# A change to a kernel

A Trainium2 kernel in raw Bass. Each change is traced through the code before it is run; then its result is given, and at the end why.

## The inputs

From the reference program:

~~~python
D_MODEL = 1024
BATCH = 1
SEQ = 256
DEPTH = 2
GRID_W = 64
CTX_LEN = 256
N_EVEN = (DEPTH + 1) // 2
N_ODD = DEPTH // 2
N_MOD = 6
NORM_EPS = 1e-6
ROPE_BASE = 10000.0
Q_BLOCK = 128
NEG_INF = -1e30
A_GROUPS = 4
A_GROUP_DIM = 128
A_WIDTH = A_GROUPS * A_GROUP_DIM
CHUNK = 128
B_HEADS = 4
B_HEAD_DIM = 64
B_WIDTH = B_HEADS * 2 * B_HEAD_DIM
EVEN_IN = 2 * A_WIDTH + 3 * B_WIDTH
C_HEADS = 8
C_HEAD_DIM = 64
C_WIDTH = C_HEADS * C_HEAD_DIM
WIN_H = 8
WIN_W = 16
D_HEADS = 4
D_NOPE = 64
D_ROPE = 32
D_VDIM = 128
Q_LORA = 256
KV_LORA = 128
D_WIDTH = D_HEADS * D_VDIM
ODD_IN = 3 * C_WIDTH + Q_LORA + KV_LORA + D_ROPE
MIX_WIDTH = A_WIDTH + B_WIDTH
D_FF = 2816
N_EXPERTS = 8
TOP_K = 2
D_FF_EXPERT = 3584
kernel_name = 'hybrid_diffusion_trunk'
~~~

The reference program's inputs, by name, type and shape:

~~~text
x: float32 [1, 256, 1024]
c: float32 [1, 1024]
ctx: float32 [1, 256, 1024]
c_ctx: float32 [1024]
w_mod: float32 [2, 1024, 6144]
b_mod: float32 [2, 6144]
norm_g: float32 [2, 4, 1024]
ev_w_in: float32 [1, 1024, 2560]
ev_w_out: float32 [1, 1024, 1024]
sgu_w: float32 [1, 4, 128, 128]
sgu_b: float32 [1, 4, 128]
sgu_g: float32 [1, 512]
diff_lq1: float32 [1, 64]
diff_lk1: float32 [1, 64]
diff_lq2: float32 [1, 64]
diff_lk2: float32 [1, 64]
diff_subln_g: float32 [1, 128]
ffn_w1: float32 [1, 1024, 2816]
ffn_w3: float32 [1, 1024, 2816]
ffn_w2: float32 [1, 2816, 1024]
od_w_in: float32 [1, 1024, 1952]
od_w_out: float32 [1, 1024, 1024]
na_rpb: float32 [1, 8, 15, 31]
mla_gq: float32 [1, 256]
mla_w_uq: float32 [1, 256, 384]
mla_gkv: float32 [1, 128]
mla_w_ukv: float32 [1, 128, 768]
router_w: float32 [1, 1024, 8]
moe_w1: float32 [1, 8, 1024, 3584]
moe_w3: float32 [1, 8, 1024, 3584]
moe_w2: float32 [1, 8, 3584, 1024]
~~~

## The kernel

This version passes the check below. Parts that the changes do not touch are left out, as marked.

~~~python
import math
import numpy as np
import concourse.bass as bass
from concourse import mybir
from contextlib import ExitStack
F32 = mybir.dt.float32
F32R = mybir.dt.float32r
I32 = mybir.dt.int32
U32 = mybir.dt.uint32
ALU = mybir.AluOpType
ACT = mybir.ActivationFunctionType
AX = mybir.AxisListType.X
P = 128
D = 1024
KT = D // P
CTX = 256
TOK = 512
# ... lines 18 to 27 left out
OD_IN = 1952
FF = 2816
FT = FF // P
NE = 8
FFE = 3584
JE = FFE // 512
UNIT = 2048
NRAW = 6
NSPLIT = 2
NSP_E = 3
# ... lines 38 to 44 stand in the diff
    i = np.arange(P)
# ... lines 46 to 56 left out
    start = np.clip(q - WIN_W // 2, 0, GRID - WIN_W)
# ... lines 58 to 63 stand in the diff
        inv = (1.0 / (np.float32(10000.0) ** (np.arange(n, dtype=np.float32) / np.float32(n)))).astype(np.float32)
# ... lines 65 to 72 left out
    return c, tab.reshape(P, 4 * SEQ)
# ... lines 74 to 106 stand in the diff
    for j in range(1, JE):
        order += [("a", j), ("b", j), ("d", j - 1)]
    return order + [("d", JE - 1)]
ORDER = expert_order()
NU = 2 * len(ORDER)
def trunk(nc, w, out):
    ctx = ExitStack()
    with ctx:
        def sb(name, shape, dt=F32):
            return ctx.enter_context(nc.sbuf_tensor(name, shape, dt))
        sems = {}
        def S(name):
            if name not in sems:
                sems[name] = ctx.enter_context(nc.semaphore(name))
            return sems[name]
        RAW = sb("raw_weights", [P, NRAW, UNIT])
        SPH = sb("split_high", [P, NSPLIT, UNIT], F32R)
        SPL = sb("split_low", [P, NSPLIT, UNIT], F32R)
        X = sb("residual", [P, KT, TOK])
        HH = sb("h_high", [P, KT, TOK], F32R)
        HL = sb("h_low", [P, KT, TOK], F32R)
        Y = sb("y", [P, KT, TOK])
        CON = sb("constants", [P, C_ALL])
        TAB = sb("angles", [P, 4, SEQ])
        IDR = sb("ident_r", [P, P], F32R)
# ... lines 132 to 137 stand in the diff
        OVS = ExitStack()
        OV = OVS.enter_context(nc.sbuf_tensor("overlay", [P, 12288], F32))
# ... lines 140 to 145 left out
        PS = [ctx.enter_context(nc.psum_tensor(f"bank{i}", [P, 512], F32)) for i in range(8)]
        ident, ones = CON[:, C_ID:C_ID + P], CON[:, C_ONE:C_ONE + P]
# ... lines 148 to 157 left out
        PB = Y[:, 0:4, :]
# ... lines 159 to 163 left out
        G = ov(0, FT * 512, FT, 512)
# ... lines 165 to 171 left out
        UNITS = weight_units(w)
# ... lines 173 to 182 stand in the diff
            elif kind == "latent":
                latent_at = r
                release.append(("mla_full", 12))
            else:
# ... lines 187 to 194 stand in the diff
            g = u % NSP_E
            if g < NSPLIT:
                return SPH[:, g, :], SPL[:, g, :]
# ... lines 198 to 202 left out
        def norm(name, nt, src, width, dim, ready, scratch=(SQ, RS)):
# ... lines 204 to 208 left out
        N = {
            "n0": norm("n0", KT, xs(0), TOK, D, ("x_in", lambda t: t + 1)),
            "n1": norm("n1", KT, ys(0), TOK, D, ("y_evac0", lambda t: t + 1)),
            "n2": norm("n2", KT, xs(0), TOK, D, ("n1_res", lambda t: t + 1)),
            "n3": norm("n3", KT, ys(0), TOK, D, ("ffn_evac", lambda t: KT)),
            "n4": norm("n4", KT, xs(0), TOK, D, ("n3_res", lambda t: t + 1)),
# ... lines 215 to 226 left out
        for i, name in enumerate(NORMS):
            N[name]["tiles_before"], N[name]["index"] = tiles, i
# ... lines 229 to 250 stand in the diff
            ins.then_inc(S("vector_step"), 1)
            dve.wait_ge(S("vector_step"), own_steps[0])
        def dve_rstd(dve, n):
            dve.wait_ge(*norm_root(n["name"]))
# ... lines 255 to 258 left out
        def dve_modulate(dve, n, c0, full=False):
            nt, wd = n["nt"], n["width"]
# ... lines 261 to 263 left out
                dve.tensor_tensor(TMP[:, t % 2, :wd], n["src"](t), RS[:, :wd], ALU.mult)\
# ... lines 265 to 274 left out
        def act_modulate(act, n, l, which, c0, full=False):
            a, sh = mod_vectors(l, which)
            nt, wd = n["nt"], n["width"]
# ... lines 278 to 289 left out
        def dve_residual(dve, n, l, which, c0):
            gg = VEC[:, l, 2 * which + 1]
            nt, wd = n["nt"], n["width"]
            def tmp(t):
                dve.tensor_tensor(TMP[:, t % 2, :wd], n["src"](t), RS[:, :wd], ALU.mult)\
# ... lines 295 to 307 left out
        def act_split(act, s):
            r = split_at[s]
            act.wait_ge(S(f"raw{r % NRAW}"), need[r])
            if s >= NSPLIT:
                act.wait_ge(*unit_used(s - NSPLIT))
            act.activation(SPH[:, s % NSPLIT, :], raw_of(r), ACT.Copy).then_inc(S("split_high_done"), 1)
        def dve_split(dve, s):
# ... lines 315 to 330 stand in the diff
            for j in range(2):
                if free[j] is not None:
                    pe.wait_ge(*free[j])
                parts = 1 if kind == "f" else 2
                for q in range(parts):
                    for k in range(KT):
                        if hready is not None and j == 0 and q == 0:
                            pe.wait_ge(S(hready), k + 1)
                        if kind == "f":
                            a = slice(256 * k + offs[j], 256 * k + offs[j] + P)
                            m = three(pe, banks[j][:, :TOK - c0], hi[:, a], lo[:, a], HH[:, k, c0:TOK],
                                      HL[:, k, c0:TOK], k == 0, k == KT - 1)
                        else:
                            tt = 2 * j + q
                            a, b = slice(P * tt, P * tt + P), slice(256 * k, 256 * k + 256)
                            m = three(pe, banks[j][:, 256 * q:256 * q + 256], HH[:, k, a], HL[:, k, a],
                                      hi[:, b], lo[:, b], k == 0, k == KT - 1)
# ... lines 348 to 371 stand in the diff
            return dve.scalar_tensor_tensor(VEC[:, l, which], MOD[:, l, m:m + 8, :], plus_one, g, ALU.add, ALU.mult)
        att0 = []
# ... lines 374 to 396 left out
        def pe_attention(pe, a, units, between=None):
            for i in range(len(units) + 2):
                if i < len(units):
                    u = units[i]
                    if i >= 2:
                        pe.wait_ge(S(f"exp{a}"), i - 1)
                    for m in range(len(u["q"])):
                        last = pe.matmul(PS[2 * (i % 2) + m][:, :P * u["nk"]], u["q"][m], u["k"][m],
                                         start=True, stop=True)
                    last.then_inc(S(f"scores{a}"), 1)
                if between is not None:
                    between(i)
                if 1 <= i <= len(units):
                    u = units[i - 1]
                    pe.wait_ge(S(f"prob{a}"), i)
                    if i >= 2:
                        pe.wait_ge(S(f"pt{a}"), i - 1)
                    for kt in range(u["nk"]):
                        last = pe.transpose(PS[4][:, P * kt:P * kt + P], PB[:, 2 * ((i - 1) % 2), P * kt:P * kt + P],
                                            ident)
                    last.then_inc(S(f"ptrans{a}"), 1)
                if i >= 2:
                    u = units[i - 2]
                    pe.wait_ge(S(f"pt{a}"), i - 1)
                    if i >= 3:
                        pe.wait_ge(S(f"o_evac{a}"), i - 2)
                    for kt in range(u["nk"]):
                        last = pe.matmul(PS[5][u["o"], :P], u["v"][kt], PT[:, i % 2, P * kt:P * kt + P],
                                         start=(kt == 0), stop=(kt == u["nk"] - 1))
                    last.then_inc(S(f"o{a}"), 1)
        def act_attention(act, a, units):
            for i in range(len(units) + 2):
                if i < len(units):
# ... lines 430 to 434 left out
                    for m in range(len(u["q"])):
                        src = PB[:, 2 * (i % 2), :n] if u["bias"] else PS[2 * (i % 2) + m][:, :n]
# ... lines 437 to 519 left out
        def dve_rope(dve, l):
            for i, (x, r, c, s) in enumerate(ropes(l)):
# ... lines 522 to 529 left out
                dve.tensor_tensor(x, t1, t2, ALU.add).then_inc(S(f"roped{l}"), 1)
        block = ctx.enter_context(nc.Block())
        @block.sync
        def _(sp):
            sp.dma_start(CON[:, :], w["consts"]).then_inc(S("consts_in"), 16)
# ... lines 535 to 544 left out
            sp.dma_start(OV[V_SUB:V_SUB + 1, P:2 * P], w["diff_subln_g"]).then_inc(S("rows_in"), 16)
# ... lines 546 to 552 stand in the diff
                        dst = dst.rearrange("p (k n) -> p k n", k=shape[0])
                    sp.dma_start(dst, src).then_inc(S(f"raw{r % NRAW}"), 16)
            def expert_load(b, e, u):
                kind, j = ORDER[u // 2]
                i = u % 2
                if kind == "d":
                    src = w["moe_w2"][0][e].rearrange("(k p) n -> p k n", p=P)[:, 4 * j + 2 * i:4 * j + 2 * i + 2, :]
                    dst = RAW[:, u % NRAW, :].rearrange("p (k n) -> p k n", k=2)
                else:
                    m = w["moe_w1" if kind == "a" else "moe_w3"][0][e].rearrange("(k p) n -> p k n", p=P)
                    src = m[:, 4 * i:4 * i + 4, 512 * j:512 * j + 512]
                    dst = RAW[:, u % NRAW, :].rearrange("p (k n) -> p k n", k=4)
                sp.dma_start(dst, src).then_inc(S(f"eraw{u % NRAW}"), 16)
            def experts(b):
                g0 = b * NE * NU
                for u in range(NRAW):
                    if b == 0:
                        sem, v = release[len(UNITS) - NRAW + (u - len(UNITS)) % NRAW]
# ... lines 571 to 583 left out
            for r in range(len(UNITS)):
                if r >= NRAW:
                    sem, v = release[r - NRAW]
# ... lines 587 to 598 left out
        def _(pool):
            pool.dma_start(Y[:, 0:4, :].rearrange("p (t f) n -> p t (f n)", t=2),
                           w["ctx"][0].rearrange("(t p) d -> p t d", p=P)).then_inc(S("tokens_in"), 16)
            pool.dma_start(Y[:, 4:8, :].rearrange("p (t f) n -> p t (f n)", t=2),
                           w["x"][0].rearrange("(t p) d -> p t d", p=P)).then_inc(S("tokens_in"), 16)
            for i, k in enumerate(("diff_lq1", "diff_lk1", "diff_lq2", "diff_lk2")):
# ... lines 605 to 612 stand in the diff
                if i >= 2:
# ... lines 614 to 626 left out
                pool.tensor_tensor(b, b, neg, ALU.add).then_inc(S("bias_ready"), 1)
        @block.scalar
        def _(act):
            act.wait_ge(S("consts_in"), 16)
            act.activation(IDR[:, :], ident, ACT.Copy).then_inc(S("ident_r"), 1)
# ... lines 632 to 650 stand in the diff
                    elif s < 4:
# ... lines 652 to 654 left out
                    elif s < 8:
                        act.activation(QK[:, 2 * (s - 4) + j, :], b[:, :], ACT.Copy).then_inc(S("ev_evac"), 1)
# ... lines 657 to 664 left out
            for g in range(4):
# ... lines 666 to 672 stand in the diff
                    act.wait_ge(S("squares_used"), N[f"sub{h - 2}"]["tiles_before"] + 1)
                act_squares(act, n)
                act_root(act, n)
# ... lines 676 to 715 stand in the diff
            act_squares(act, N["n3"])
            act_root(act, N["n3"])
# ... lines 718 to 728 stand in the diff
                    elif s < 4:
                        act.activation(KC[:, 2 * (s - 2) + j, :], b[:, :], ACT.Copy).then_inc(S("od_evac"), 1)
# ... lines 731 to 734 left out
                    elif s == 6:
                        act.activation(CQ[:, j, :], b[:, :SEQ], ACT.Copy).then_inc(S("od_evac"), 1)
                    elif j == 0:
                        act.activation(CKV, b[:, :], ACT.Copy).then_inc(S("od_evac"), 1)
# ... lines 739 to 745 left out
            for i in range(12):
                act.wait_ge(S("mla_full"), i + 1)
                b = PS[i % 2]
                if i < 4:
                    act.activation(QD[0:96, i, :], b[0:96, :SEQ], ACT.Copy).then_inc(S("mla_evac"), 1)
                elif i < 8:
# ... lines 752 to 765 stand in the diff
            act_squares(act, N["n6"])
            act_root(act, N["n6"])
            act_modulate(act, N["n6"], 1, 1, 256, full=True)
            for i in range(4):
                act.wait_ge(S("htok_full"), i + 1)
                t, f = i // 2, i % 2
                act.activation(HTH[:, t, 512 * f:512 * f + 512], PS[i][:, :], ACT.Copy).then_inc(S("htok_high"), 1)
            act.wait_ge(S("top_diff"), 1)
            act.activation(RT[:, 64:66], RT[:, 66:68], ACT.Exp).then_inc(S("top_exp"), 1)
            def experts(b):
                g0 = b * NE * NU
                for i in range(4):
                    act.wait_ge(S("pt_full"), 4 * b + i + 1)
                    act.activation(MPT[:, 2 * i:2 * i + 2, :], PS[i][:, :].rearrange("p (e n) -> p e n", e=2),
                                   ACT.Copy).then_inc(S("mpt_done"), 1)
# ... lines 781 to 789 left out
                with act.Fori(0, NE) as e:
                    for i, (kind, j) in enumerate(ORDER):
# ... lines 792 to 798 left out
                        kind, j = ORDER[i - 1]
# ... lines 800 to 810 left out
                    for c in range(2):
                        act.wait_ge(S("yg"), e * 2 + (2 * NE * b + c + 1))
                        act.activation(YEH[:, 512 * c:512 * c + 512],
                                       YG[:, 2 * c:2 * c + 2, :].rearrange("p a n -> p a n") if False else
                                       YG[:, 2 * c:2 * c + 2, :], ACT.Copy).then_inc(S("ye_high"), 1)
# ... lines 816 to 821 left out
            for i in range(4):
                act.wait_ge(S("out_full"), i + 1)
                act.activation(OUTT[:, i // 2, 512 * (i % 2):512 * (i % 2) + 512], PS[i][:, :], ACT.Copy)\
# ... lines 825 to 830 stand in the diff
            dve.tensor_copy(BM[:, :], PS[0][:, 0:96]).then_inc(S("cols_done"), 1)
# ... lines 832 to 845 left out
            for f in range(KT):
                dve.wait_ge(S("x_full"), f + 1)
# ... lines 848 to 862 stand in the diff
                        last = dve.bn_stats(Y[:, 5, 8 * t:8 * t + 6], SV[:, t, :])
# ... lines 864 to 869 left out
                if s == 5:
                    dve.wait_ge(S("sgu_std"), 1)
                    link(dve, dve.reciprocal(SM[:, 40:44], SM[:, 36:40]))
                    for t in range(TT):
# ... lines 874 to 888 stand in the diff
                if g >= 2:
                    dve.wait_ge(S("sgu_out"), g - 1)
                bias = SBB[:, P * g:P * g + P].rearrange("p (o n) -> p o n", o=1).to_broadcast([P, TT, P])
# ... lines 892 to 897 left out
                dve.wait_ge(S("sgu_high"), g + 1)
# ... lines 899 to 905 stand in the diff
                dve.scalar_tensor_tensor(OUN[:, h, :], OUN[:, h, :], SM[:, 24:25], n["rs"], ALU.mult, ALU.mult)\
                   .then_inc(S("sub_out"), 1)
            for h in range(4):
# ... lines 909 to 948 stand in the diff
            dve_rstd(dve, N["n3"])
            dve.wait_ge(S("ffn_evac"), 8)
            dve_residual(dve, N["n3"], 0, 1, 0)
# ... lines 952 to 959 stand in the diff
                for t in range(tiles):
# ... lines 961 to 970 stand in the diff
# ... lines 971 to 982 left out
            dve.wait_ge(S("direct_used"), len(direct_at))
# ... lines 984 to 1023 left out
            def experts(b):
# ... lines 1025 to 1048 left out
                with dve.Fori(0, NE) as e:
                    for i, (kind, j) in enumerate(ORDER):
# ... lines 1051 to 1057 left out
                        kind, j = ORDER[i - 1]
# ... lines 1059 to 1096 left out
        def _(pe):
            pe.wait_ge(S("consts_in"), 16)
            pe.wait_ge(S("rows_in"), 8 * 16)
            pe.transpose(PS[0][:, 0:96], OV[0:96, 0:P], CON[0:96, C_ID:C_ID + 96]).then_inc(S("cols_full"), 1)
# ... lines 1101 to 1104 left out
            for f in range(KT):
                if f >= 2:
                    pe.wait_ge(S("x_in"), f - 1)
                for t in range(TT):
                    c = f * P
                    src = Y[:, 2 * t:2 * t + 2, :].rearrange("p f n -> p (f n)")[:, c:c + P]
                    last = pe.transpose(PS[f % 2][:, P * t:P * t + P], src, ident)
                last.then_inc(S("x_full"), 1)
            pe.wait_ge(S("raw0"), need[0])
# ... lines 1114 to 1131 stand in the diff
            pe.wait_ge(S("ev_evac"), 20)
            for g in range(4):
# ... lines 1134 to 1137 left out
                                     start=True, stop=True)
# ... lines 1139 to 1170 stand in the diff
                    k = 2 * d + r
                    pe.wait_ge(S("gk_low"), k + 1)
                    for m in range(8):
                        a = slice(D * r + P * m, D * r + P * m + P)
                        last = three(pe, PS[m][:, :], hi[:, a], lo[:, a], HH[:, k % 4, :], HL[:, k % 4, :],
                                     k == 0, k == FT - 1)
                    last.then_inc(S("gk_used"), 1)
            pe.wait_ge(S("ffn_evac"), 8)
# ... lines 1179 to 1192 stand in the diff
            for i in range(12):
                if i == 0:
                    pe.wait_ge(S("latent"), 1)
                if i == 4:
                    pe.wait_ge(S("latent"), 2)
# ... lines 1198 to 1213 left out
# ... lines 1214 to 1224 stand in the diff
            r = direct_at[-1]
            pe.wait_ge(S(f"raw{r % NRAW}"), need[r])
            rw = raw_of(r)[:, 0:64].rearrange("p (k n) -> p k n", k=KT)
            pe.wait_ge(S("n6_h"), KT)
# ... lines 1229 to 1232 left out
            last.then_inc(S("direct_used"), 1)
# ... lines 1234 to 1250 left out
            def experts(b):
# ... lines 1252 to 1283 left out
                def up(e, i, xkind, j):
# ... lines 1285 to 1297 left out
                def turn(e, j):
# ... lines 1299 to 1302 left out
                    for k in range(4):
                        src = g[:, k // 2, P * (k % 2):P * (k % 2) + P]
                        last = pe.transpose(PS[6][:, P * k:P * k + P], src, ident)
                    last.then_inc(S("gt_full"), 1)
                def down(e, i, j):
# ... lines 1308 to 1361 left out
            for i in range(4):
                pe.wait_ge(S("n7_res"), 4 * (i % 2) + 4)
                for k in range(4):
                    src = X[:, 4 * (i % 2) + k, CTX + P * (i // 2):CTX + P * (i // 2) + P]
# ... lines 1366 to 1386 left out
~~~

## The check

Each version is built for the chip and then run in the instruction-level simulator with its race detector on. The run must end, and the outputs must be finite and agree with the reference within bounds. A version can fail by a data race, a semaphore race, a deadlock, NaN or inf, wrong values, a read of memory that it has not written, or a refusal by the build. The simulator fills memory that was never written with NaN and refuses most reads of bytes that still belong to an earlier tile.

## Change 1, to the kernel above

~~~diff
--- before.py
+++ after.py
@@ -38,7 +38,8 @@
 CAP = 128
 LAM_INIT = 0.8 - 0.6 * math.exp(-0.3 * 0)
 C_ID, C_ONE, C_R0, C_R1, C_TRI, C_IOTA, C_MASK, C_NEG = 0, 128, 256, 384, 480, 608, 736, 800
-C_ALL = 864
+C_SEL = 864
+C_ALL = 896
 V_NG, V_C, V_GQ, V_GKV, V_SUB, V_SG, V_ALL = 0, 64, 80, 82, 83, 84, 88
 def constants():
     c = np.zeros((P, C_ALL), np.float32)
@@ -58,6 +59,8 @@
     inside = (k[None, :] >= start[:, None]) & (k[None, :] < start[:, None] + WIN_W)
     c[:, C_MASK:C_MASK + GRID] = inside
     c[:, C_NEG:C_NEG + GRID] = np.where(inside, 0.0, -1e30)
+    for r in range(64):
+        c[r, C_SEL + 2 * (r % 16) + (r // 16) % 2] = 1.0
     t = np.arange(SEQ)
     def angles(dim):
         n = dim // 4
@@ -74,33 +77,28 @@
 def weight_units(w):
     def cols(m, c0, n=256):
         return [(0, (KT, n), m.rearrange("(k p) n -> p k n", p=P)[:, :, c0:c0 + n])]
-    def mod(l, m):
-        return "direct", cols(w["w_mod"][l], 256 * m)
-    units = [("direct", [(0, (4, P), w["sgu_w"][0].rearrange("g p q -> p g q"))])]
-    units += [mod(0, m) for m in range(8)]
+    def mods(l, m0, m1):
+        return [("split", f"mod{l}", cols(w["w_mod"][l], 256 * m)) for m in range(m0, m1)]
+    units = [("direct", "sgu", [(0, (4, P), w["sgu_w"][0].rearrange("g p q -> p g q"))])]
+    units += mods(0, 0, 8)
     for s in range(10):
-        units.append(("split", cols(w["ev_w_in"][0], 256 * s)))
-        if s < 8:
-            units += [mod(0, 8 + 2 * s), mod(0, 9 + 2 * s)]
-    units += [mod(1, m) for m in range(24)]
-    units += [("split", cols(w["ev_w_out"][0], 256 * s)) for s in range(4)]
+        units.append(("split", "ev", cols(w["ev_w_in"][0], 256 * s)))
+        units += mods(0, 8 + 2 * s, min(10 + 2 * s, 24))
+    units += [("split", "evo", cols(w["ev_w_out"][0], 256 * s)) for s in range(4)]
     for s in range(FT // 2):
-        units += [("split", cols(w["ffn_w1"][0], 256 * s)), ("split", cols(w["ffn_w3"][0], 256 * s))]
+        units += [("split", "up", cols(w["ffn_w1"][0], 256 * s)), ("split", "up", cols(w["ffn_w3"][0], 256 * s))]
+        units += mods(1, s, min(s + 1, 8))
     down = w["ffn_w2"][0].rearrange("(k p) n -> p k n", p=P)
-    units += [("split", [(0, (2, D), down[:, 2 * s:2 * s + 2, :])]) for s in range(FT // 2)]
+    units += [("split", "down", [(0, (2, D), down[:, 2 * s:2 * s + 2, :])]) for s in range(FT // 2)]
     od = w["od_w_in"][0]
-    units += [("split", cols(od, 256 * s)) for s in range(7)]
-    units.append(("split", cols(od, OD_IN - 256)))
-    units.append(("latent", [(0, (2, 384), w["mla_w_uq"][0].rearrange("(k p) n -> p k n", p=P)),
-                             (768, (768,), w["mla_w_ukv"][0])]))
-    units += [("split", cols(w["od_w_out"][0], 256 * s)) for s in range(4)]
-    units.append(("direct", [(0, (KT, NE), w["router_w"][0].rearrange("(k p) n -> p k n", p=P))]))
+    for s in range(8):
+        units.append(("split", "od", cols(od, min(256 * s, OD_IN - 256))))
+        units += mods(1, 8 + 2 * s, 10 + 2 * s)
+    units.append(("latent", "latent", [(0, (2, 384), w["mla_w_uq"][0].rearrange("(k p) n -> p k n", p=P)),
+                                       (768, (768,), w["mla_w_ukv"][0])]))
+    units += [("split", "odo", cols(w["od_w_out"][0], 256 * s)) for s in range(4)]
+    units.append(("direct", "router", [(0, (KT, NE), w["router_w"][0].rearrange("(k p) n -> p k n", p=P))]))
     return units
-S_EV, S_EVO = 0, 10
-S_UP, S_DOWN = S_EVO + 4, S_EVO + 4 + FT
-S_OD = S_DOWN + FT // 2
-S_ODO = S_OD + 8
-S_END = S_ODO + 4
 NORMS = ["n0", "sub0", "sub1", "sub2", "sub3", "n1", "n2", "n3", "n4", "cq", "ckv", "n5", "n6", "n7"]
 def expert_order():
     order = [("a", 0), ("b", 0)]
@@ -132,6 +130,9 @@
         BM = sb("b_mod_cols", [P, 96])
         VC = sb("vector_cols", [P, V_ALL])
         SC = sb("silu_c", [P, KT, 2])
+        SCR = sb("silu_c_halves", [P, 4 * KT + P], F32R)
+        MROW = sb("mod_row_buffers", [4, 2, 512])
+        MT = sb("mod_tiles", [64, 2, P])
         MOD = sb("modulation", [P, 2, 48, 2])
         VEC = sb("affine", [P, 2, 4, KT, 2])
         SM = sb("small", [P, 64])
@@ -173,10 +174,15 @@
         need, count = [], [0] * NRAW
         release, ns, nd = [], 0, 0
         split_at, direct_at = [], []
-        for r, (kind, parts) in enumerate(UNITS):
+        of = {}
+        full_after = []
+        for r, (kind, stage, parts) in enumerate(UNITS):
             count[r % NRAW] += 16 * len(parts)
             need.append(count[r % NRAW])
             if kind == "split":
+                of.setdefault(stage, []).append(ns)
+                full_after.append((full_after[-1] if ns else 0)
+                                  + (0 if stage == "down" else 1 if stage[:3] == "mod" else 2))
                 ns += 1
                 split_at.append(r)
                 release.append(("split_low_done", ns))
@@ -187,8 +193,16 @@
                 nd += 1
                 direct_at.append(r)
                 release.append(("direct_used", nd))
-        assert ns == S_END
-        raw_base = list(count)
+        stage_of = [UNITS[r][1] for r in split_at]
+        def run(stage):
+            s, last, out_, i = of[stage][0], of[stage][-1], [], 0
+            while s <= last or (s < ns and stage_of[s][:3] == "mod"):
+                mod = stage_of[s][:3] == "mod"
+                out_.append((s, None if mod else i))
+                i += not mod
+                s += 1
+            return out_
+        mod_index = {s: i for i, s in enumerate(of["mod0"] + of["mod1"])}
         def raw_of(r):
             return RAW[:, r % NRAW, :]
         def esplit(u):
@@ -229,22 +243,25 @@
             tiles += N[name]["nt"]
         def norm_root(name):
             return S("norm_root"), N[name]["index"] + 1
+        def act_square(act, n, t):
+            act.wait_ge(S(n["ready"][0]), n["ready"][1](t))
+            if t >= 2:
+                act.wait_ge(S("squares_used"), n["tiles_before"] + t - 1)
+            act.activation(n["sq"][:, t % 2, :n["width"]], n["src"](t), ACT.Square).then_inc(S("squares"), 1)
         def act_squares(act, n):
             for t in range(n["nt"]):
-                act.wait_ge(S(n["ready"][0]), n["ready"][1](t))
-                if t >= 2:
-                    act.wait_ge(S("squares_used"), n["tiles_before"] + t - 1)
-                act.activation(n["sq"][:, t % 2, :n["width"]], n["src"](t), ACT.Square)\
-                   .then_inc(S("squares"), 1)
+                act_square(act, n, t)
         def act_root(act, n):
             act.wait_ge(S("squares_used"), n["tiles_before"] + n["nt"])
             act.activation(n["rs"][:, :n["width"]], PS[6][:, :n["width"]], ACT.Sqrt,
                            bias=SM[:, 0:1], scale=1.0 / n["dim"]).then_inc(S("norm_root"), 1)
+        def pe_sum(pe, n, t):
+            pe.wait_ge(S("squares"), n["tiles_before"] + t + 1)
+            pe.matmul(PS[6][:, :n["width"]], ones, n["sq"][:, t % 2, :n["width"]],
+                      start=(t == 0), stop=(t == n["nt"] - 1)).then_inc(S("squares_used"), 1)
         def pe_sums(pe, n):
             for t in range(n["nt"]):
-                pe.wait_ge(S("squares"), n["tiles_before"] + t + 1)
-                pe.matmul(PS[6][:, :n["width"]], ones, n["sq"][:, t % 2, :n["width"]],
-                          start=(t == 0), stop=(t == n["nt"] - 1)).then_inc(S("squares_used"), 1)
+                pe_sum(pe, n, t)
         own_steps = [0]
         def link(dve, ins):
             own_steps[0] += 1
@@ -315,16 +332,23 @@
             dve.wait_ge(S("split_high_done"), s + 1)
             dve.tensor_tensor(SPL[:, s % NSPLIT, :], raw_of(split_at[s]), SPH[:, s % NSPLIT, :].bitcast(F32),
                               ALU.subtract).then_inc(S("split_low_done"), 1)
+        def upto(eng, one):
+            at = [0]
+            def to(s):
+                while at[0] <= min(s, ns - 1):
+                    one(eng, at[0])
+                    at[0] += 1
+            return to
         def three(pe, ps, wh, wl, xh, xl, first, last):
             pe.matmul(ps, wh, xh, start=first, stop=False)
             pe.matmul(ps, wh, xl, start=False, stop=False)
             return pe.matmul(ps, wl, xh, start=False, stop=last)
         def bank_full(s, j):
-            return S("bank_full"), 2 * (s if s < S_DOWN else s - FT // 2) + j + 1
+            return S("bank_full"), full_after[s] - 1 + j
         def unit_used(s):
-            if S_DOWN <= s < S_OD:
-                return S("gk_used"), 2 * (s - S_DOWN) + 2
-            return bank_full(s, 1)
+            if s in of["down"]:
+                return S("gk_used"), 2 * of["down"].index(s) + 2
+            return S("bank_full"), full_after[s]
         def gemm_unit(pe, s, kind, c0, banks, free, hready=None, offs=(0, 128)):
             hi, lo = SPH[:, s % NSPLIT, :], SPL[:, s % NSPLIT, :]
             pe.wait_ge(S("split_low_done"), s + 1)
@@ -348,24 +372,44 @@
                 if j == 0:
                     m.then_inc(S("bank_full"), 1)
             m.then_inc(S("bank_full"), 1)
-        def mod_unit(pe, d, l, m):
-            r = direct_at[d]
-            pe.wait_ge(S(f"raw{r % NRAW}"), need[r])
-            for j in range(2):
-                c = 96 * l + 4 * m + 2 * j
-                for k in range(KT):
-                    a = 256 * k + 128 * j
-                    last = pe.matmul(PS[7][:, c:c + 2], raw_of(r)[:, a:a + P], SC[:, k, :],
-                                     start=(k == 0), stop=(k == KT - 1))
-            last.then_inc(S("direct_used"), 1)
-        def dve_mod(dve, step, l, m0, m1):
-            n = m1 - m0
-            dve.tensor_tensor(MOD[:, l, m0:m1, :],
-                              PS[7][:, 96 * l + 2 * m0:96 * l + 2 * m1].rearrange("p (m v) -> p m v", v=2),
-                              BM[:, 48 * l + m0:48 * l + m1].rearrange("p (m o) -> p m o", o=1)
-                              .to_broadcast([P, n, 2]),
-                              ALU.add).then_inc(S("mod_evac"), 1)
-            dve.wait_ge(S("mod_evac"), step)
+        def pe_mod(pe, s):
+            i = mod_index[s]
+            if i % 2 == 0 and i >= 2:
+                pe.wait_ge(S("mod_rows"), i // 2)
+            pe.wait_ge(S("split_low_done"), s + 1)
+            o = PS[7][:, 256 * (i % 2):256 * (i % 2) + 256]
+            for k in range(KT):
+                for half in (SPH, SPL):
+                    last = pe.matmul(o, SCR[:, 4 * k:4 * k + P], half[:, s % NSPLIT, 256 * k:256 * k + 256],
+                                     start=(k == 0 and half is SPH), stop=(k == KT - 1 and half is SPL))
+            last.then_inc(S("bank_full"), 1)
+        def act_mod(act, s):
+            i = mod_index[s]
+            if i % 2 == 0:
+                return
+            n = i // 2
+            act.wait_ge(*unit_used(s))
+            if n >= 2:
+                act.wait_ge(S("mod_moved"), 64 * (n - 1))
+            act.activation(MROW[:, n % 2, :], PS[7][0:4, :], ACT.Copy).then_inc(S("mod_rows"), 1)
+        def pool_mod(pool, n):
+            pool.wait_ge(S("mod_rows"), n + 1)
+            if n >= 8 and n % 4 == 0:
+                pool.wait_ge(S("mod_full"), n // 4 - 1)
+            for r in range(4):
+                pool.dma_start(MT[16 * r + 4 * (n % 4):16 * r + 4 * (n % 4) + 4, (n // 4) % 2, :],
+                               MROW[r:r + 1, n % 2, :].rearrange("r (m c) -> r m c", m=4)).then_inc(S("mod_moved"), 16)
+        def pe_mod_third(pe, t):
+            pe.wait_ge(S("mod_moved"), 64 * 4 * (t + 1))
+            pe.matmul(PS[6][:, 0:32], MT[0:64, t % 2, :], CON[0:64, C_SEL:C_SEL + 32],
+                      start=True, stop=True).then_inc(S("mod_full"), 1)
+        def dve_mod_third(dve, t):
+            l, m0 = t // 3, 16 * (t % 3)
+            dve.wait_ge(S("mod_full"), t + 1)
+            dve.tensor_tensor(MOD[:, l, m0:m0 + 16, :], PS[6][:, 0:32].rearrange("p (m v) -> p m v", v=2),
+                              BM[:, 48 * l + m0:48 * l + m0 + 16].rearrange("p (m o) -> p m o", o=1)
+                              .to_broadcast([P, 16, 2]), ALU.add).then_inc(S("mod_evac"), 1)
+            dve.wait_ge(S("mod_evac"), t + 1)
         def dve_affine(dve, l, which, plus_one, m):
             g = VC[:, V_NG + 8 * (4 * l + which):V_NG + 8 * (4 * l + which) + 8]\
                 .rearrange("p (m o) -> p m o", o=1).to_broadcast([P, KT, 2])
@@ -546,7 +590,7 @@
             sp.dma_start(OV[V_SG:V_SG + 4, P:2 * P], w["sgu_g"][0].rearrange("(m p) -> m p", p=P))\
               .then_inc(S("rows_in"), 16)
             def load(r):
-                for off, shape, src in UNITS[r][1]:
+                for off, shape, src in UNITS[r][2]:
                     n = int(np.prod(shape))
                     dst = raw_of(r)[:, off:off + n]
                     if len(shape) == 2:
@@ -605,8 +649,12 @@
                 pool.dma_start(OV[:, 256 + 64 * i:320 + 64 * i], bass.AP(w[k].tensor, 0, [[0, P], [1, 64]]))\
                     .then_inc(S("lambda_in"), 16)
             pool.dma_start(TAB[:, :, :].rearrange("p a b -> p (a b)"), w["angles"]).then_inc(S("angles_in"), 16)
+            for n in range(4):
+                pool_mod(pool, n)
             pool.wait_ge(S("x_in"), KT)
             pool.dma_start(SBB, bass.AP(w["sgu_b"].tensor, 0, [[0, P], [1, 512]])).then_inc(S("sgu_b_in"), 16)
+            for n in range(4, 24):
+                pool_mod(pool, n)
             pool.wait_ge(S("n4_hl"), KT)
             for i in range(NB_):
                 h, qb = att1[i]["bias"]
@@ -632,19 +680,29 @@
             act.wait_ge(S("cols_done"), 2)
             act.activation(SC[:, :, 0], VC[:, V_C:V_C + 8], ACT.Silu)
             act.activation(SC[:, :, 1], VC[:, V_C + 8:V_C + 16], ACT.Silu).then_inc(S("silu_c"), 1)
+            act.wait_ge(S("silu_c"), 1)
+            act.wait_ge(S("halves_clear"), 1)
+            act.activation(SCR[:, 0:4 * KT].rearrange("p (k c) -> p k c", c=4)[:, :, 0:2], SC[:, :, :], ACT.Copy)\
+               .then_inc(S("silu_high"), 1)
+            to = upto(act, act_split)
+            to(0)
             act.wait_ge(S("lam_dots"), 1)
             act.activation(SM[:, 4:6], SM[:, 2:4], ACT.Exp).then_inc(S("lam_exp"), 1)
-            act_split(act, S_EV)
             act.wait_ge(S("eps"), 1)
-            act_squares(act, N["n0"])
+            for s in range(8):
+                to(s + 1)
+                act_mod(act, s)
+                act_square(act, N["n0"], s)
             act_root(act, N["n0"])
             act.wait_ge(S("affine"), 1)
             act_modulate(act, N["n0"], 0, 0, 0)
-            for s in range(10):
-                if s + 1 < 10:
-                    act_split(act, S_EV + s + 1)
+            for g, s in run("ev"):
+                to(g + 1)
+                if s is None:
+                    act_mod(act, g)
+                    continue
                 for j in range(2):
-                    act.wait_ge(*bank_full(S_EV + s, j))
+                    act.wait_ge(*bank_full(g, j))
                     b = PS[j]
                     if s < 2:
                         act.activation(U[:, 2 * s + j, :], b[:, :], ACT.Gelu_apprx_tanh).then_inc(S("ev_evac"), 1)
@@ -666,7 +724,6 @@
                 act.wait_ge(S("sgu_out"), g + 1)
                 act.activation(HH[:, g, :], U[:, g, :], ACT.Copy).then_inc(S("sgu_high"), 1)
             act_attention(act, 0, att0)
-            act_split(act, S_EVO)
             for h in range(4):
                 n = N[f"sub{h}"]
                 if h >= 2:
@@ -676,40 +733,38 @@
             for h in range(4):
                 act.wait_ge(S("sub_out"), h + 1)
                 act.activation(HH[:, 4 + h, :], OUN[:, h, :], ACT.Copy).then_inc(S("sub_high"), 1)
-            for s in range(4):
-                if s + 1 < 4:
-                    act_split(act, S_EVO + s + 1)
+            for g, s in run("evo"):
+                to(g + 1)
                 for j in range(2):
-                    act.wait_ge(*bank_full(S_EVO + s, j))
+                    act.wait_ge(*bank_full(g, j))
                     act.activation(Y[:, 2 * s + j, :], PS[j][:, :], ACT.Copy).then_inc(S("y_evac0"), 1)
-            act_split(act, S_UP)
             act_squares(act, N["n1"])
             act_root(act, N["n1"])
             act_squares(act, N["n2"])
             act_root(act, N["n2"])
             act_modulate(act, N["n2"], 0, 1, 0)
-            for s in range(FT):
-                if s + 1 < FT:
-                    act_split(act, S_UP + s + 1)
+            for g, s in run("up"):
+                to(g + 1)
+                if s is None:
+                    act_mod(act, g)
+                    continue
                 if s % 2 == 0:
                     p = s // 2
                     for j in range(2):
-                        act.wait_ge(*bank_full(S_UP + s, j))
+                        act.wait_ge(*bank_full(g, j))
                         if p >= 2:
                             act.wait_ge(S("g_done"), 2 * (p - 2) + j + 1)
-                        act.activation(Y[:, 2 * (p % 2) + j, :], PS[4 * (p % 2) + j][:, :], ACT.Silu)\
+                        act.activation(Y[:, 2 * (p % 2) + j, :], PS[(4 * p + j) % 6][:, :], ACT.Silu)\
                            .then_inc(S("silu_done"), 1)
-            act_split(act, S_DOWN)
             for k in range(FT):
                 act.wait_ge(S("g_done"), k + 1)
                 if k == 0:
-                    act.wait_ge(*unit_used(S_DOWN - 1))
+                    act.wait_ge(*unit_used(of["up"][-1]))
                 if k >= 4:
                     act.wait_ge(S("gk_used"), k - 3)
                 act.activation(HH[:, k % 4, :], G[:, k, :], ACT.Copy).then_inc(S("gk_high"), 1)
-                if k % 2 == 1 and k // 2 + 1 < FT // 2:
-                    act_split(act, S_DOWN + k // 2 + 1)
-            act_split(act, S_OD)
+                if k % 2 == 1:
+                    to(of["down"][k // 2] + 1)
             act.wait_ge(S("gk_used"), FT)
             for m in range(4):
                 act.activation(Y[:, m, :], PS[m][:, :], ACT.Copy).then_inc(S("ffn_evac"), 1)
@@ -718,11 +773,13 @@
             act_squares(act, N["n4"])
             act_root(act, N["n4"])
             act_modulate(act, N["n4"], 1, 0, 0)
-            for s in range(8):
-                if s + 1 < 8:
-                    act_split(act, S_OD + s + 1)
+            for g, s in run("od"):
+                to(g + 1)
+                if s is None:
+                    act_mod(act, g)
+                    continue
                 for j in range(2):
-                    act.wait_ge(*bank_full(S_OD + s, j))
+                    act.wait_ge(*bank_full(g, j))
                     b = PS[j]
                     if s < 2:
                         act.activation(QC[:, 2 * s + j, :], b[:, :SEQ], ACT.Copy).then_inc(S("od_evac"), 1)
@@ -752,14 +809,12 @@
                     act.activation(KD[0:64, i - 4, :], b[0:64, :], ACT.Copy).then_inc(S("mla_evac"), 1)
                 else:
                     act.activation(VD[:, i - 8, :], b[:, :], ACT.Copy).then_inc(S("mla_evac"), 1)
-            act.wait_ge(*unit_used(S_ODO - 1))
+            act.wait_ge(*unit_used(of["odo"][0] - 1))
             act_attention(act, 1, att1)
-            act_split(act, S_ODO)
-            for s in range(4):
-                if s + 1 < 4:
-                    act_split(act, S_ODO + s + 1)
+            for g, s in run("odo"):
+                to(g + 1)
                 for j in range(2):
-                    act.wait_ge(*bank_full(S_ODO + s, j))
+                    act.wait_ge(*bank_full(g, j))
                     act.activation(Y[:, 2 * s + j, 256:512], PS[j][:, :SEQ], ACT.Copy).then_inc(S("y_evac1"), 1)
             act_squares(act, N["n5"])
             act_root(act, N["n5"])
@@ -825,6 +880,7 @@
                    .then_inc(S("out_ready"), 1)
         @block.vector
         def _(dve):
+            dve.memset(SCR[:, :].bitcast(F32), 0.0).then_inc(S("halves_clear"), 1)
             link(dve, dve.memset(SM[:, :], 0.0))
             dve.memset(SM[:, 0:1], EPS).then_inc(S("eps"), 1)
             dve.wait_ge(S("cols_full"), 2)
@@ -848,15 +904,20 @@
                 dve.tensor_copy(X[:, f, :], PS[f % 2][:, :]).then_inc(S("x_in"), 1)
             dve.wait_ge(S("direct_used"), 1)
             dve.tensor_copy(WST, PS[2][:, :]).then_inc(S("wst"), 1)
-            dve_split(dve, S_EV)
-            dve.wait_ge(S("direct_used"), 9)
-            dve_mod(dve, 1, 0, 0, 16)
+            dve.wait_ge(S("silu_high"), 1)
+            scr = SCR[:, 0:4 * KT].rearrange("p (k c) -> p k c", c=4)
+            dve.tensor_tensor(scr[:, :, 2:4], SC[:, :, :], scr[:, :, 0:2].bitcast(F32), ALU.subtract)\
+               .then_inc(S("silu_low"), 1)
+            to = upto(dve, dve_split)
+            to(8)
+            dve_mod_third(dve, 0)
             dve_affine(dve, 0, 0, 1.0, 8).then_inc(S("affine"), 1)
             dve_rstd(dve, N["n0"])
             dve_modulate(dve, N["n0"], 0)
-            for s in range(10):
-                if s + 1 < 10:
-                    dve_split(dve, S_EV + s + 1)
+            for g, s in run("ev"):
+                to(g + 1)
+                if s == 6:
+                    dve_mod_third(dve, 1)
                 if s == 4:
                     dve.wait_ge(S("ev_evac"), 8)
                     for t in range(TT):
@@ -874,15 +935,14 @@
                         last = dve.tensor_scalar(SV[:, t, :], SV[:, t, :], Y[:, 5, 64 + 2 * t:65 + 2 * t],
                                                  SM[:, 40 + t:41 + t], ALU.subtract, ALU.mult)
                     last.then_inc(S("sgu_v"), 1)
-            dve.wait_ge(S("direct_used"), 25)
-            dve_mod(dve, 2, 0, 16, 48)
+            dve_mod_third(dve, 2)
             dve_affine(dve, 0, 1, 0.0, 16)
             dve_affine(dve, 0, 2, 1.0, 32)
             dve_affine(dve, 0, 3, 0.0, 40).then_inc(S("affine"), 1)
             dve.wait_ge(S("angles_in"), 16)
             dve_rope(dve, 0)
             dve.wait_ge(S("sgu_b_in"), 16)
-            dve.wait_ge(*unit_used(S_EV + 9))
+            dve.wait_ge(*unit_used(of["ev"][-1]))
             for g in range(4):
                 t1 = Y[:, 4 + g % 2, :]
                 dve.wait_ge(S("sgu_full"), g + 1)
@@ -899,7 +959,6 @@
                 dve.tensor_tensor(HL[:, g, :], U[:, g, :], HH[:, g, :].bitcast(F32), ALU.subtract)\
                    .then_inc(S("mix0"), 1)
             dve_attention(dve, 0, att0)
-            dve_split(dve, S_EVO)
             for h in range(4):
                 n = N[f"sub{h}"]
                 dve_rstd(dve, n)
@@ -909,40 +968,31 @@
                 dve.wait_ge(S("sub_high"), h + 1)
                 dve.tensor_tensor(HL[:, 4 + h, :], OUN[:, h, :], HH[:, 4 + h, :].bitcast(F32), ALU.subtract)\
                    .then_inc(S("mix0"), 1)
-            dve.wait_ge(S("direct_used"), 49)
-            dve_mod(dve, 3, 1, 0, 48)
-            dve_affine(dve, 1, 0, 1.0, 8)
-            dve_affine(dve, 1, 1, 0.0, 16)
-            dve_affine(dve, 1, 2, 1.0, 32)
-            dve_affine(dve, 1, 3, 0.0, 40).then_inc(S("affine"), 1)
-            dve.wait_ge(S("affine"), 3)
-            for s in range(3):
-                dve_split(dve, S_EVO + s + 1)
-            dve_split(dve, S_UP)
+            to(of["evo"][-1] + 1)
             dve_rstd(dve, N["n1"])
             dve_residual(dve, N["n1"], 0, 0, 0)
             dve.wait_ge(S("n1_res"), KT)
             dve_rstd(dve, N["n2"])
             dve_modulate(dve, N["n2"], 0)
-            for s in range(FT):
-                if s + 1 < FT:
-                    dve_split(dve, S_UP + s + 1)
-                if s % 2 == 1:
+            for g, s in run("up"):
+                to(g + 1)
+                if s is not None and s % 2 == 1:
                     p = s // 2
                     for j in range(2):
-                        dve.wait_ge(*bank_full(S_UP + s, j))
+                        dve.wait_ge(*bank_full(g, j))
                         dve.wait_ge(S("silu_done"), 2 * p + j + 1)
-                        dve.tensor_tensor(G[:, 2 * p + j, :], PS[4 * (p % 2) + 2 + j][:, :],
+                        dve.tensor_tensor(G[:, 2 * p + j, :], PS[(4 * p + 2 + j) % 6][:, :],
                                           Y[:, 2 * (p % 2) + j, :], ALU.mult).then_inc(S("g_done"), 1)
-            dve_split(dve, S_DOWN)
+                if s == 19:
+                    dve_mod_third(dve, 3)
+                    dve_affine(dve, 1, 0, 1.0, 8).then_inc(S("affine"), 1)
             dve.wait_ge(S("g_done"), FT)
             for k in range(FT):
                 dve.wait_ge(S("gk_high"), k + 1)
                 dve.tensor_tensor(HL[:, k % 4, :], G[:, k, :], HH[:, k % 4, :].bitcast(F32), ALU.subtract)\
                    .then_inc(S("gk_low"), 1)
-                if k % 2 == 1 and k // 2 + 1 < FT // 2:
-                    dve_split(dve, S_DOWN + k // 2 + 1)
-            dve_split(dve, S_OD)
+                if k % 2 == 1:
+                    to(of["down"][k // 2] + 1)
             dve.wait_ge(S("gk_used"), FT)
             for m in range(4, 8):
                 dve.tensor_copy(Y[:, m, :], PS[m][:, :]).then_inc(S("ffn_evac"), 1)
@@ -952,8 +1002,10 @@
             dve.wait_ge(S("n3_res"), KT)
             dve_rstd(dve, N["n4"])
             dve_modulate(dve, N["n4"], 0)
-            for s in range(7):
-                dve_split(dve, S_OD + s + 1)
+            for g, s in run("od"):
+                to(g + 1)
+                if s == 6:
+                    dve_mod_third(dve, 4)
             for name, gain, tiles in (("cq", V_GQ, 2), ("ckv", V_GKV, 1)):
                 n = N[name]
                 dve_rstd(dve, n)
@@ -961,10 +1013,14 @@
                     last = dve.scalar_tensor_tensor(n["src"](t), n["src"](t), VC[:, gain + t:gain + t + 1],
                                                     n["rs"][:, :n["width"]], ALU.mult, ALU.mult)
                 last.then_inc(S("latent"), 1)
+            dve_mod_third(dve, 5)
+            dve_affine(dve, 1, 1, 0.0, 16)
+            dve_affine(dve, 1, 2, 1.0, 32)
+            dve_affine(dve, 1, 3, 0.0, 40).then_inc(S("affine"), 1)
+            dve.wait_ge(S("affine"), 4)
             dve_rope(dve, 1)
             dve_attention(dve, 1, att1)
-            for s in range(4):
-                dve_split(dve, S_ODO + s)
+            to(ns - 1)
             dve_rstd(dve, N["n5"])
             dve_residual(dve, N["n5"], 1, 0, 256)
             dve.wait_ge(S("n5_res"), KT)
@@ -1114,18 +1170,21 @@
             for g in range(4):
                 last = pe.transpose(PS[2][:, P * g:P * g + P], raw_of(0)[:, P * g:P * g + P], ident)
             last.then_inc(S("direct_used"), 1)
-            pe.wait_ge(S("silu_c"), 1)
-            for m in range(8):
-                mod_unit(pe, 1 + m, 0, m)
-            pe_sums(pe, N["n0"])
-            pe.wait_ge(S("mod_evac"), 1)
-            for s in range(10):
+            pe.wait_ge(S("silu_low"), 1)
+            for s in range(8):
+                pe_mod(pe, s)
+                pe_sum(pe, N["n0"], s)
+            pe.wait_ge(*norm_root("n0"))
+            pe_mod_third(pe, 0)
+            for g, s in run("ev"):
+                if s is None:
+                    pe_mod(pe, g)
+                    continue
+                if s in (6, 9):
+                    pe_mod_third(pe, 1 if s == 6 else 2)
                 kind = "t" if s in (2, 3, 8, 9) else "f"
                 free = [(S("ev_evac"), 2 * s - 1 + j) if s else None for j in range(2)]
-                gemm_unit(pe, S_EV + s, kind, 0, PS, free, "n0_hl" if s == 0 else None)
-                if s < 8:
-                    mod_unit(pe, 9 + 2 * s, 0, 8 + 2 * s)
-                    mod_unit(pe, 10 + 2 * s, 0, 9 + 2 * s)
+                gemm_unit(pe, g, kind, 0, PS, free, "n0_hl" if s == 0 else None)
             pe_rope(pe, 0, lambda i: (S("ev_evac"), 9 + i))
             pe.wait_ge(S("sgu_v"), 1)
             pe.wait_ge(S("wst"), 1)
@@ -1139,32 +1198,34 @@
                 last.then_inc(S("sgu_full"), 1)
             pe.wait_ge(S("roped0"), 8)
             pe.wait_ge(S("sgu_mixed"), 4)
-            pe.wait_ge(S("mod_evac"), 2)
-            def layer1_modulation(i):
-                for m in range(2 * i, min(2 * i + 2, 24)):
-                    mod_unit(pe, 25 + m, 1, m)
-            pe_attention(pe, 0, att0, layer1_modulation)
+            pe.wait_ge(S("mod_evac"), 3)
+            pe_attention(pe, 0, att0)
             for h in range(4):
                 if h >= 1:
                     pe.wait_ge(*norm_root(f"sub{h - 1}"))
                 pe_sums(pe, N[f"sub{h}"])
-            for s in range(4):
+            for g, s in run("evo"):
                 free = [(S("y_evac0"), 2 * s - 1 + j) if s else None for j in range(2)]
-                gemm_unit(pe, S_EVO + s, "f", 0, PS, free, "mix0" if s == 0 else None)
+                gemm_unit(pe, g, "f", 0, PS, free, "mix0" if s == 0 else None)
             pe_sums(pe, N["n1"])
             pe.wait_ge(*norm_root("n1"))
             pe_sums(pe, N["n2"])
-            pe.wait_ge(S("mod_evac"), 3)
-            for s in range(FT):
-                p, v = s // 2, s % 2
+            for g, s in run("up"):
+                if s is None:
+                    pe_mod(pe, g)
+                    continue
+                if s == 18:
+                    pe_mod_third(pe, 3)
                 free = [None, None]
-                if p >= 2:
-                    free = [(S("g_done"), 2 * (p - 2) + j + 1) for j in range(2)]
-                gemm_unit(pe, S_UP + s, "f", 0, PS[4 * (p % 2) + 2 * v:4 * (p % 2) + 2 * v + 2], free,
-                          "n2_hl" if s == 0 else None)
+                for j in range(2):
+                    f = 2 * s + j - 6
+                    if f >= 0:
+                        free[j] = (S("g_done" if f // 2 % 2 else "silu_done"), 2 * (f // 4) + f % 2 + 1)
+                gemm_unit(pe, g, "f", 0, [PS[(2 * s + j) % 6] for j in range(2)], free, "n2_hl" if s == 0 else None)
+            pe.wait_ge(S("mod_evac"), 4)
             pe.wait_ge(S("g_done"), FT)
             for d in range(FT // 2):
-                s = S_DOWN + d
+                s = of["down"][d]
                 hi, lo = SPH[:, s % NSPLIT, :], SPL[:, s % NSPLIT, :]
                 pe.wait_ge(S("split_low_done"), s + 1)
                 for r in range(2):
@@ -1179,14 +1240,22 @@
             pe_sums(pe, N["n3"])
             pe.wait_ge(*norm_root("n3"))
             pe_sums(pe, N["n4"])
-            for s in range(8):
+            for g, s in run("od"):
+                if s is None:
+                    pe_mod(pe, g)
+                    continue
+                if s == 6:
+                    pe_mod_third(pe, 4)
                 kind, c0 = ("t", 0) if s in (4, 5) else ("f", 256 if s in (0, 1, 6) else 0)
                 free = [(S("od_evac"), 2 * s - 1 + j) if s else None for j in range(2)]
-                gemm_unit(pe, S_OD + s, kind, c0, PS, free, "n4_hl" if s == 0 else None,
+                gemm_unit(pe, g, kind, c0, PS, free, "n4_hl" if s == 0 else None,
                           offs=(96, 128) if s == 7 else (0, 128))
+            pe.wait_ge(S("mod_evac"), 5)
             pe_sums(pe, N["cq"])
             pe.wait_ge(*norm_root("cq"))
             pe_sums(pe, N["ckv"])
+            pe.wait_ge(*norm_root("ckv"))
+            pe_mod_third(pe, 5)
             r = latent_at
             pe.wait_ge(S(f"raw{r % NRAW}"), need[r])
             uq, ukv = raw_of(r)[:, 0:768].rearrange("p (k n) -> p k n", k=2), raw_of(r)[:, 768:1536]
@@ -1214,11 +1283,12 @@
             pe_rope(pe, 1, lambda i: (S("mla_evac"), 12))
             pe.wait_ge(S("roped1"), 8)
             pe_attention(pe, 1, att1)
-            for s in range(4):
+            for g, s in run("odo"):
                 free = [(S("y_evac1"), 2 * s - 1 + j) if s else None for j in range(2)]
                 if s == 0:
                     pe.wait_ge(S("o_evac1"), len(att1))
-                gemm_unit(pe, S_ODO + s, "f", 256, PS, free)
+                gemm_unit(pe, g, "f", 256, PS, free)
+            pe.wait_ge(S("mod_evac"), 6)
             pe_sums(pe, N["n5"])
             pe.wait_ge(*norm_root("n5"))
             pe_sums(pe, N["n6"])
~~~

### Trace

1. The hunks in order.
- Constants: C_SEL at 864, C_ALL 896, and a selector in rows 0-63.
- `weight_units`: modulation units become "split" units with stage names; the S_ constants go.
- Buffers: SCR, MROW, MT.
- Bookkeeping: `of`, `full_after`, `run`, `mod_index`.
- Norms: per-tile `act_square`, `pe_sum`.
- `upto`, `bank_full`, `unit_used`.
- New `pe_mod` (PS[7]), `act_mod` (MROW), `pool_mod` (MT, `mod_moved`), `pe_mod_third` (PS[6]), `dve_mod_third`.
- Queues: Pool gets 24 batches. ScalarE, VectorE and PE loops are rebuilt. The up stage rotates over six banks. Affine waits move.

2. Space, in bytes per partition.
- RAW 49152, SPH and SPL 32768, X, HH, HL, Y 65536: 147456.
- CON 3456, TAB 4096, IDR 512, OV 49152: 204672.
- BM 384, VC 352, SC 64, MOD 768, VEC 512, SM 256: 207008.
- Added: CON 128, SCR 640, MROW 4096, MT 1024, in all 5888, giving 212896.
- The Trainium skill's SBUF page leaves about 208 KiB, 212992. It fits by 96 bytes, provided left-out lines 140-145 add nothing beside the overlay.

3. Unit lists. mod0 has 8 units, then two for each ev s=0..7. At s=8 `range(24, 24)` and at s=9 `range(26, 24)` are empty, so 24. mod1 has one for each up pair 0..7, then 16 in od, so 24. Pairs n=0..23 make thirds t=0..5. `run("od")` takes the two trailing mods through its `while` condition. The indices close.

4. Arithmetic. Columns 4k..4k+3 of SCR hold the high and low halves for two vectors. `SCR[:, 4 * k:4 * k + P]` ends at 156 of 160. Only rows 0-3 are copied. Row r goes to MT partition 16r+4(n%4)+m. The selector sends it to column 2(r%16)+(r//16)%2, so rows 0 and 2 sum to vector 0, and rows 1 and 3 to vector 1. SCR is cleared before `halves_clear`, and PE waits for `silu_low`. The values are right.

5. Bank counts. A mod adds 1 to `full_after`, a GEMM 2, a down unit 0. `bank_full(s,0)` is `full_after[s] - 1`, matching PE's increments. Down uses `gk_used`, and unit 0 of od carries the count across. No stale count.

6. Does the start deadlock? ScalarE at s=0 splits 1 and squares tile 0; PE runs mod 0, then sum 0. At s=1 ScalarE splits 2 after unit 0, copies pair 0 after unit 1, and squares tile 1. PE's mod 2 waits `mod_rows` 1, already reachable. At s=7 ScalarE splits unit 8 once unit 6 is used. Pool batches 0..3 follow `mod_rows` 1..4, and third 0 asks for 256. No cycle.

7. PS[7]. Even i≥2 waits `mod_rows` i//2, so ScalarE has left the bank. The second half's `start=True` clears bits of a finished group, which the PSUM page permits. Down writes bank 7 after `g_done` 22, which follows ScalarE's copy of pair 15; od mods follow `ffn_evac` 8. Closed.

8. PS[6]. Third 0 waits n0's root, and ev s=0 waits `n0_hl`, after VectorE's read. VectorE reads third 1 at s=6 before the later splits, so PE's third 2 at s=9 follows it. The up stage uses banks 0-5, and `mod_evac` 4 precedes down. The later joins are `mod_evac` 5 and 6. The banks of `pe_rope` are left out.

9. Up rotation. Unit s uses (2s+j)%6. At s=3, f=0: `silu_done` 1. At s=4, f=2: `g_done` 1. At s=21, j=1, f=37: unit 18 is even, `silu_done` 2*9+2=20. Each names the reader of that bank.

10. Affine. VEC for layer 0's residual lost the wait on affine 3. Can VectorE read it stale? Later VectorE increments (`roped0`) go to PE, and attention comes back through PE and ScalarE; on a FIFO engine this orders the writes first. Layer 1's remainder has `wait_ge(S("affine"), 4)`. Closed.

11. MT reuse: n=8 waits `mod_full` 1, n=12 waits 2, n=20 waits 4. Each is the third that read that slot.

12. MROW reuse. For n=2 ScalarE does `act.wait_ge(S("mod_moved"), 64 * (n - 1))`, 64, then overwrites slot 0. Pool issues batch 0 as four DMAs of 16 after `mod_rows` 1, and batch 1 as four more after `mod_rows` 2. Nothing makes Pool wait for batch 0 to land. ScalarE's `mod_rows` 2 precedes its n=2 wait, so batch 1 may be in flight while 64 is awaited. Can batch 1's increments meet the wait? All eight DMAs increment the same semaphore. The skill's DMA page says every DMA is counted by up to 16 engines that finish independently, and that two DMAs in flight on one semaphore can let a wait pass before the first has landed. One queue does not order completions. A count of 64 can therefore combine parts of both batches while a batch 0 read of MROW is unfinished.

13. Does another wait hide it? Between pairs 1 and 2 ScalarE waits for the raw loads, `bank_full`, x_in and `squares_used`, and none follows the DMAs of Pool's batches. So the slot 0 overwrite has only that wait.

14. `pe_mod_third(1)` waits 512 at ev s=6. By then PE has issued mods up to m=19, so pairs 8 and 9 may be in `mod_rows`. Pool's batch 8 waits only for `mod_full` 1, already met, and `mod_rows` 9. Its increments can stand in for missing ones of batch 7, whose bytes PE reads from MT slot 1. Third 0 is safe: batch 4 needs PE's later mods. The existing raw loads use one semaphore per slot, each reused only after a release, so they do not share this shape.

15. Shape: the DMA source is [1,4,128] and the target [4,128]; element counts agree and partitions sit in dim 0 on both sides. Whether the builder minds is not shown.

16. Arithmetic, banks, MT release and progress close. The fault met first is the count of 64 on `mod_moved` in `act_mod` at n=2, then the 512 in third 1. Both waits can be met by increments from different DMAs, so a semaphore race is forecast. The doubt is whether the detector treats DMAs of one Pool queue as completing in order; if it does, the version would likely pass.

Verdict before the run: it fails with a semaphore race (chance of passing: 36 in 100).

### Result

The version was refused by the build.

~~~text
AssertionError: ran out of SBUF while allocating tensor overlay (dt.float32[128, 12288]); need 49152B, have 49088B (base=180256, top=229344)
  line 1454, in kernel: trunk(nc, w, out)
  line 140, in trunk: OV = OVS.enter_context(nc.sbuf_tensor("overlay", [P, 12288], F32))
~~~

## Trying a fix

The message says the overlay needs 49152 bytes per partition and has 49088, from base 180256 to top 229344: 64 short. Recounting the printed tensors allocated before it gives 163744, so 16512 bytes of the base lie outside that list, likely 16384 of reserve and 128 more. The top is 32 below 224 KiB. Step 2's spare 96 bytes therefore becomes minus 64. The change set this off by adding 5888 bytes, of which `MROW` takes 4096 for two rows of 512. A repair must return at least 64 bytes. One row buffer returns 2048, and ScalarE must then wait for every earlier batch, `64 * n`, before it copies pair n. `MROW` is the best place because that wait also leaves one batch in flight, which cures the shared counts of steps 12 and 14.

~~~diff
--- before.py
+++ after.py
@@ -132,5 +132,5 @@
         SC = sb("silu_c", [P, KT, 2])
         SCR = sb("silu_c_halves", [P, 4 * KT + P], F32R)
-        MROW = sb("mod_row_buffers", [4, 2, 512])
+        MROW = sb("mod_row_buffers", [4, 512])
         MT = sb("mod_tiles", [64, 2, P])
         MOD = sb("modulation", [P, 2, 48, 2])
@@ -390,7 +390,7 @@
             n = i // 2
             act.wait_ge(*unit_used(s))
-            if n >= 2:
-                act.wait_ge(S("mod_moved"), 64 * (n - 1))
-            act.activation(MROW[:, n % 2, :], PS[7][0:4, :], ACT.Copy).then_inc(S("mod_rows"), 1)
+            if n >= 1:
+                act.wait_ge(S("mod_moved"), 64 * n)
+            act.activation(MROW[:, :], PS[7][0:4, :], ACT.Copy).then_inc(S("mod_rows"), 1)
         def pool_mod(pool, n):
             pool.wait_ge(S("mod_rows"), n + 1)
@@ -399,5 +399,5 @@
             for r in range(4):
                 pool.dma_start(MT[16 * r + 4 * (n % 4):16 * r + 4 * (n % 4) + 4, (n // 4) % 2, :],
-                               MROW[r:r + 1, n % 2, :].rearrange("r (m c) -> r m c", m=4)).then_inc(S("mod_moved"), 16)
+                               MROW[r:r + 1, :].rearrange("r (m c) -> r m c", m=4)).then_inc(S("mod_moved"), 16)
         def pe_mod_third(pe, t):
             pe.wait_ge(S("mod_moved"), 64 * 4 * (t + 1))
~~~

The base falls to 178208, so the overlay has 51136 bytes and 1984 remain. Batch n starts only after `mod_rows` n+1, which follows ScalarE's wait for 64n, so its increments cannot stand in for older ones. Pool's `mod_full` waits name thirds that PE reaches without the blocked copy, so no cycle appears. Risks are later allocations in left-out lines, the [1,4,128] to [4,128] DMA shapes, and faults the refusal hid. Chance of passing: 56 in 100.

The patched version passed the check.

The run confirms that halving `MROW` cures the shortage; the patched version was not run on a chip. The waits were never tested apart from the smaller buffer, so the cure of steps 12 and 14 rests on reading. Given up is the second row buffer: the copy of one pair no longer overlaps the DMAs of the pair before. Cutting `MT` to one slot, with earlier `mod_full` waits, would also return enough. The 16384 and 128 bytes are a guess.

## Why change 1 failed

The deciding rule is the allocator's limit, which the message gives; the sizes come from the code. An SBUF tensor with few partitions still reserves its free-dimension bytes on all 128, so the two slots of `MROW` cost their full length although they hold four rows. Before the change 54976 bytes were free for `overlay`, and that slack of 5824 protected these lines.

On a chip. The build refuses this version, so no program exists and nothing reaches a chip.

The trace in hindsight. Step 2 went wrong. It summed the tensors correctly to 212896, then took "about 208 KiB" as exactly 212992 and closed on "It fits by 96 bytes". A margin that thin, against a figure the skill page gives as approximate, should have stayed the leading risk. `[4, 2, 512]` was the line to suspect. Step 16 did not mention space at all and called the count of 64 "the fault met first", although a refused build comes before any race.

Steps 12 and 14 named a second fault: the shared count on `mod_moved`. In the patched version each batch after the first starts only after ScalarE has waited for all earlier ones, so later increments cannot stand in for missing ones. Whether the detector would have reported the earlier form was not run.

To carry over. When a change adds SBUF tensors to a nearly full kernel, charge each one its free-dimension bytes on every partition, and do not count a margin of about a hundred bytes against the approximate 208 KiB as a fit until the build has accepted it.
